# A change to a kernel

A Trainium2 kernel in raw Bass. Each change is traced through the code before it is run; then its result is given, and at the end why.

## The inputs

From the reference program:

~~~python
D_MODEL = 1024
BATCH = 1
SEQ = 1024
DEPTH = 2
CTX_LEN = 256
GRID_W = 64
D_BRANCH = D_MODEL // 2
N_EVEN = (DEPTH + 1) // 2
N_ODD = DEPTH // 2
POOL_WINDOWS = (2, 4, 8, 16)
POOL_GROUP = D_BRANCH // len(POOL_WINDOWS)
SHORT_CONV_W = 3
RWKV_HEAD = 64
RWKV_HEADS = D_BRANCH // RWKV_HEAD
D_DECAY_LORA = 32
D_AAA_LORA = 32
D_GATE_LORA = 96
CONF_CONV_W = 31
EVEN_IN = 6 * D_BRANCH
ODD_IN = 8 * D_BRANCH
NORM_EPS = 1e-6
LNX_EPS = 64e-5
CONF_LN_EPS = 1e-5
_first_inputs = first_inputs
_narrow_inputs = first_inputs
DEPTH_2 = 1
N_ATT_HEADS = 8
ATT_HEAD_DIM = 64
ATT_WIDTH = N_ATT_HEADS * ATT_HEAD_DIM
KV_LATENT = 128
IDX_HEADS = 4
IDX_DIM = 64
TOPK_MAX = 256
Q_BLOCK = 128
N_MLP_GROUPS = 8
MLP_GROUP_DIM = 64
MLP_WIDTH = N_MLP_GROUPS * MLP_GROUP_DIM
CHUNK = 128
MIX_WIDTH = ATT_WIDTH + MLP_WIDTH
D_FF = 2816
DEEPNORM_ALPHA = float((2 * DEPTH_2) ** 0.25)
DEEPNORM_BETA = float((8 * DEPTH_2) ** -0.25)
LN_EPS = 1e-5
_first_inputs_2 = second_inputs
def setup_inputs(seed=0):
    out = dict(first_inputs(seed))
    for name, value in second_inputs(seed + 1).items():
        if name != "x":
            out[name + "_2"] = value
    return out
def setup_inputs(seed=0):
    import zlib
    import numpy as np
    out = dict(_drawn_inputs(seed))
    spreads = {}
    factors = {'kv_norm_g_2': 2.745}
    for name, (base, spread) in spreads.items():
        noise = np.random.default_rng([zlib.crc32(name.encode()), seed]).standard_normal(out[name].shape)
        drawn = base * np.exp(spread * noise) if base else spread * noise
        out[name] = __import__('jax').numpy.asarray(drawn.astype(out[name].dtype))
    for name, factor in factors.items():
        out[name] = (out[name] * factor).astype(out[name].dtype)
    return out
~~~

## The kernel

This version passes the check below. Parts that the changes do not touch are left out, as marked.

~~~python
from contextlib import ExitStack, contextmanager
import concourse.bass as bass
import numpy as np
from concourse import mybir
P = 128
D = 1024
KD = D // P
SEQ = 1024
CTX = 256
T = SEQ + CTX
DB = 512
JB = DB // P
LINE = 64
PAD_T = SEQ + 2 + CTX
CTX_AT = SEQ + 2
# ... lines 16 to 19 left out
EXP_HALF = float(np.exp(-0.5))
# ... lines 21 to 23 left out
PAD_CHUNKS = [(0, 512), (512, 512), (1024, PAD_T - 1024)]
# ... lines 25 to 33 left out
VCOL = {}
# ... lines 35 to 41 left out
        self.base = 0
class Link:
    def __init__(self, eng, sem):
        self.eng, self.sem, self.loop, self.here = eng, sem, 0, 0
# ... lines 46 to 59 left out
    def end(self):
        self.sem.base += self.here
        self.here = 0
def program(nc, A):
# ... lines 64 to 68 left out
    dram = lambda name, shape: nc.dram_tensor(name, shape, fp32)
    proj_e = dram("proj_e", [24, P, T])
    proj_o = dram("proj_o", [32, P, T])
    scan_in = dram("scan_in", [8, JB, P, PAD_T])
    gate_o = dram("gate_o", [JB, P, PAD_T])
    scan_out = dram("scan_out", [2, P, JB, SEQ])
    proj_2 = dram("proj_2", [IN_TILES_2, P, SEQ])
    S_R, S_K, S_V, S_KK, S_LD0, S_A0, S_LD1, S_A1 = range(8)
    with root:
        def sb(ctx, name, shape):
            return ctx.enter_context(nc.sbuf_tensor(name, shape, fp32))
        def sem(name):
            return Sem(nc, root, name)
        PS = root.enter_context(nc.psum_tensor("PS", [P, 8 * 512], fp32))
        def bank(b, n=512, at=0):
            return PS[:, b * 512 + at:b * 512 + at + n]
# ... lines 85 to 88 left out
        head_ones = sb(root, "head_ones", [P, P])
        avg = sb(root, "avg", [P, P])
        mods = {w: [sb(root, f"mod_{w}{m}", [P, KD, 2]) for m in "sbg"] for w in "eo"}
        def v(name, j=0, n=1):
            return vec[:, VCOL[name] + j:VCOL[name] + j + n]
        dve_step, act_step, pool_step = sem("dve_step"), sem("act_step"), sem("pool_step")
        loaded = sem("loaded")
        w_loaded = [sem(f"w_loaded{s}") for s in range(2)]
        tile_done = [sem(f"tile_done{s}") for s in range(2)]
        evacuated = [sem(f"evacuated{s}") for s in range(2)]
        gated = [sem(f"gated{s}") for s in range(2)]
        stored = [sem(f"stored{s}") for s in range(2)]
# ... lines 101 to 104 left out
        slot_in = [sem(f"slot_in{s}") for s in range(2)]
        slot_free = [sem(f"slot_free{s}") for s in range(2)]
# ... lines 107 to 112 left out
            def _(pool):
                for q in credited:
                    pool.sem_inc(q.h, 1)
                    q.base += 1
                for e, i in EPS.items():
                    nc.gpsimd.memset(epsc[:, i:i + 1], e).then_inc(pool_step.h, 1)
                nc.gpsimd.memset(avg[:, :], 1.0 / D).then_inc(pool_step.h, 1)
# ... lines 120 to 152 left out
            def end(self):
                summed.base += KD - 1
                totalled.base += len(self.chunks)
                if self.squares:
                    squared.base += KD
# ... lines 158 to 176 left out
                def _(act):
                    act.wait_ge(loaded.h, 6 * 16)
                    for n, name in enumerate(("c", "c_ctx")):
                        nc.scalar.activation(cs[:, :, n], v(name, 0, 8), ACT.Silu).then_inc(act_step.h, 1)
                    for n in range(KD):
                        totals.square(act, n)
# ... lines 183 to 218 left out
        sq_done, sum_done, std_done, norm_done, mean_done, cen_done = [
            sem(n) for n in ("sq_done", "sum_done", "std_done", "norm_done", "mean_done", "cen_done")]
        def norm_stage(name, src, dst, chunks, kt, eps, centre, gain, bias, out_dram=None):
# ... lines 222 to 365 left out
            def end(self):
                high_ready.base += self.kt * len(self.chunks)
                parts_ready.base += self.kt * len(self.chunks)
# ... lines 369 to 473 left out
                    def _(sp):
                        for m in range(n_tiles):
                            ring.load(sp, m // 2, m % 2, weights_of(m))
                    if head:
                        @block.gpsimd
                        def _(pool):
                            head.on_pool(pool)
# ... lines 481 to 561 left out
                    def _(pe):
                        norm.on_pe(pe)
# ... lines 564 to 572 left out
                    def _(dve):
                        norm.centre_all(dve)
                        for c in range(len(MAIN_CHUNKS)):
                            norm.scale_chunk(dve, c)
                    @block.sync
                    def _(sp):
                        for c, (t, w) in enumerate(MAIN_CHUNKS):
                            for k in range(1, KD, 2):
                                sp.wait_ge(high_ready.h, high_ready.base + norm.count(c, k))
                                sp.dma_start(A["out"][:, k - 1:k + 1, t:t + w], xT[:, k - 1:k + 1, t:t + w])                                    .then_inc(stored[0].h, 16)
                        sp.wait_ge(stored[0].h, stored[0].base + 16 * KD)
# ... lines 584 to 609 left out
        def deepnorm_update(n, at, alpha=ALPHA):
            x = xT[:, n, 0:SEQ]
            return nc.vector.scalar_tensor_tensor(x, x, alpha, PS[:, at:at + SEQ], ALU.mult, ALU.add)
        def even_branch_stage(yT):
# ... lines 614 to 619 left out
            with ExitStack() as ctx:
# ... lines 621 to 635 left out
                with nc.Block("even_branch") as block:
# ... lines 637 to 658 left out
                    def _(act):
                        for i in range(JB):
# ... lines 661 to 664 left out
                            for n, f in enumerate((ZA, ZB)):
                                nc.scalar.activation(silus[:, n, :], tin[:, s, f, :], ACT.Silu)\
                                    .then_inc(std_done.h, 1)
                    @block.vector
                    def _(dve):
# ... lines 670 to 673 left out
                        for i, window in enumerate(POOL_WINDOWS):
                            s = i % 2
                            dve.wait_ge(slot_in[s].h, slot_in[s].base + 16 * (i // 2 + 1))
# ... lines 677 to 685 left out
                            if i:
                                dve.wait_ge(tile_done[0].h, tile_done[0].base + i)
# ... lines 688 to 691 left out
                            nc.vector.tensor_tensor(pooled[:, :], pooled[:, :], tin[:, s, U, :], ALU.subtract)\
                                .then_inc(gated[0].h, 1)
# ... lines 694 to 704 left out
                            dve.wait_ge(std_done.h, std_done.base + 2 * i + 2)
                            link(nc.vector.tensor_tensor(yT[:, JB + i, :], yT[:, JB + i, :], silus[:, 1, :], ALU.mult))
                            dve.wait_ge(tile_done[0].h, tile_done[0].base + i + 1)
                            nc.vector.scalar_tensor_tensor(yT[:, i, :], PS[:, 0:T], v("pool_scale", i), silus[:, 0, :],
                                                           ALU.mult, ALU.mult).then_inc(evacuated[0].h, 1)
                            dve.wait_ge(evacuated[0].h, evacuated[0].base + i + 1)
                            dve.sem_inc(slot_free[s].h, 1)
                        link.end()
            loaded.base += 32
            for s in range(2):
                slot_in[s].base += 32
                slot_free[s].base += 2
            gated[0].base += JB
            evacuated[0].base += JB
            tile_done[0].base += JB
# ... lines 720 to 898 stand in the diff
            LOADS = 48
            CTX_TURNS, MAIN_TURNS = CTX // P, SEQ // P
            LAST = CTX_TURNS + MAIN_TURNS - 1
# ... lines 902 to 905 left out
            M_STRICT, M_INCL, M_PAIR, M_PAIR_T, M_EYE, M_QUAD, M_LEVELS = 0, 1, 2, 3, 4, 5, 6
            T_V, T_A, T_B, T_K = range(4)
            halves = [slice(0, HALF), slice(HALF, P)]
            with ExitStack() as ctx:
# ... lines 910 to 914 left out
                cum = sb(ctx, "cum", [P, 2, JB, P])
                cex = sb(ctx, "cex", [P, 2, JB, P])
                E1 = sb(ctx, "E1", [P, 2, JB, P])
                tok = sb(ctx, "tok", [P, 4, NC, JB, P])
                plog = sb(ctx, "plog", [P, 2, 2, 2, JB, NC])
                fold = sb(ctx, "fold", [P, 2, NC, 2, JB])
# ... lines 921 to 939 left out
                S = {n: sem(n).h for n in names}
                scan_stored, scan_in_sem = stored[0], slot_in[0]
# ... lines 942 to 954 left out
                with nc.Block("scan") as block:
# ... lines 956 to 973 left out
                    def _(dve):
# ... lines 975 to 986 left out
                        def prepare(g, p):
                            dve.wait_ge(scan_in_sem.h, g * LOADS + (scan_in_sem.base + LOADS))
                            for d in range(2):
# ... lines 990 to 1010 left out
                                first, second = d, 1 - d
# ... lines 1012 to 1043 left out
                        def body(g, p, out):
# ... lines 1045 to 1049 left out
                            def decayed(dst, c, b):
                                dst = dst[:, c].rearrange("p u (q t) -> p (u q) t", q=2)
# ... lines 1052 to 1062 left out
                            def pairs(h):
                                dst = X0[:, :].rearrange("p c (h j) t -> p c h j t", h=2)[:, :, h]
# ... lines 1065 to 1072 left out
                            pairs(1).then_inc(S["masked"], 1)
# ... lines 1074 to 1076 left out
                            for lv in range(1, LEVELS + 1):
                                for c in range(NC):
# ... lines 1079 to 1085 left out
                                    else:
                                        at = M_LEVELS + 2 * (lv - 2)
# ... lines 1088 to 1117 left out
                        all_turns(body)
                        link.end()
                    @block.scalar
                    def _(act):
# ... lines 1122 to 1134 stand in the diff
                                pass
                        def body(g, p, out):
                            last = g == LAST
                            exps = [iter(()) if last else exponentials(g + 1, 1 - p, d) for d in range(2)]
                            def move(dst, src, done, n, ready):
                                act.wait_ge(S[done], n)
                                nc.scalar.activation(dst, src, ACT.Copy).then_inc(S[ready], 1)
# ... lines 1142 to 1207 left out
                    def _(pe):
                        def body(g, p, out):
# ... lines 1210 to 1250 left out
                            def spread(place, src, lhsT, rhs_, done):
                                for j, h, d in units:
                                    u, at = unit_at(j, h), halves[src(h, d)]
# ... lines 1254 to 1474 left out
                    def _(act):
                        for j in range(JB):
                            s = j % 2
                            act.wait_ge(slot_in[s].h, slot_in[s].base + 32 * (j // 2 + 1))
                            nc.scalar.activation(tin[:, s, 1], tin[:, s, 1], ACT.Sigmoid).then_inc(sq_done.h, 1)
# ... lines 1480 to 1510 left out
                    def _(sp):
                        sp.dma_start(zd[:, :, :], proj_o[ZD_AT:ZD_AT + JB].rearrange("j p t -> p j t")[:, :, 0:SEQ])\
                            .then_inc(loaded.h, 16)
                    @block.scalar
                    def _(act):
                        nc.scalar.activation(cv[:, :, :], cv[:, :, :], ACT.Silu).then_inc(act_step.h, 1)
                        act.wait_ge(loaded.h, loaded.base + 16)
                        nc.scalar.activation(zd[:, :, :], zd[:, :, :], ACT.Silu).then_inc(act_step.h, 1)
                    @block.vector
                    def _(dve):
                        dve.wait_ge(act_step.h, act_step.base + 2)
                        nc.vector.tensor_tensor(yT[:, JB:2 * JB, 0:SEQ], cv[:, :, :], zd[:, :, :], ALU.mult)\
                            .then_inc(dve_step.h, 1)
# ... lines 1524 to 1539 left out
                            def _(sp):
                                for m in range(2 * n_hid):
                                    ring.load(sp, m // 2, m % 2, w_up[2 * first + m])
                            if head:
                                @block.gpsimd
                                def _(pool):
                                    head.on_pool(pool)
# ... lines 1547 to 1633 left out
                    def _(sp):
                        sp.dma_start(z[:, :, :], proj_2[8:16].rearrange("n p t -> p n t")).then_inc(loaded.h, 16)
                        sp.dma_start(ws[:, :, :], A["gmlp_ws"]).then_inc(loaded.h, 16)
                        sp.dma_start(bs[:, :, :], A["gmlp_bs"]).then_inc(loaded.h, 16)
                        sp.dma_start(tri[:, :], A["tri"]).then_inc(loaded.h, 16)
                    @block.scalar
                    def _(act):
                        act.wait_ge(loaded.h, loaded.base + 64)
                        nc.scalar.activation(z[:, :, :].rearrange("p n t -> p (n t)"),
                                             z[:, :, :].rearrange("p n t -> p (n t)"), ACT.Gelu_apprx_tanh)\
                            .then_inc(act_step.h, 1)
                    @block.vector
                    def _(dve):
                        dve.wait_ge(loaded.h, loaded.base + 64)
                        nc.vector.tensor_tensor(ws[:, :, :], ws[:, :, :], tri[:, :].unsqueeze(1).to_broadcast([P, 8, P]),
                                                ALU.mult).then_inc(dve_step.h, 1)
# ... lines 1650 to 1692 left out
        def attention_stage(mT):
            NQ = SEQ // P
            NH = 8
            with ExitStack() as ctx:
# ... lines 1697 to 1719 left out
                    def _(dve):
                        nc.vector.memset(one_row[:, :], 1.0).then_inc(dve_step.h, 1)
# ... lines 1722 to 1746 left out
                    def _(act):
                        for h in range(NH):
                            act.wait_ge(tile_done[0].h, tile_done[0].base + h + 1)
                            s = h % 2
                            nc.scalar.activation(qabs[:, h, :], PS[:, s * 1024:s * 1024 + 1024], ACT.Copy, scale=0.125)\
                                .then_inc(act_step.h, 1)
                    @block.vector
                    def _(dve):
                        dve.wait_ge(tile_done[1].h, tile_done[1].base + 1)
                        nc.vector.tensor_copy(ctok[:, :, :].rearrange("p n c -> p (n c)"), PS[:, 2048:3072])
                        nc.vector.tensor_scalar(wis[:, :, :].rearrange("p n h -> p (n h)"), bank(6, 32), 0.5, None,
                                                ALU.mult).then_inc(dve_step.h, 1)
# ... lines 1759 to 1771 left out
                bias = sb(ctx, "bias", [P, 2, SEQ])
# ... lines 1773 to 1780 left out
                with nc.Block("attention") as block:
# ... lines 1782 to 1843 left out
                    def _(act):
# ... lines 1845 to 1854 left out
                        for b in range(NQ):
# ... lines 1856 to 1875 left out
                            for h in range(NH):
# ... lines 1877 to 1880 left out
                                nc.scalar.activation(pr[:, h % 2, 0:width], sm[:, h % 2, 0:width], ACT.Exp,
                                                     bias=nmx[:, h % 2:h % 2 + 1], accum_out=rs[:, h % 2:h % 2 + 1])\
# ... lines 1883 to 1891 left out
                    def _(dve):
# ... lines 1893 to 1938 left out
                        for b in range(NQ):
# ... lines 1940 to 1960 left out
                            for h in range(NH):
# ... lines 1962 to 1966 left out
                                nc.vector.reciprocal(ri[:, s:s + 1], rs[:, s:s + 1]).then_inc(S["a_inverse"], 1)
# ... lines 1968 to 1971 left out
        def mod_cols(w):
            scale, shift, _ = mods[w]
# ... lines 1974 to 2017 left out
        out_stage()
def constants():
    i = np.arange(P)
# ... lines 2021 to 2026 stand in the diff
    row, col = h[:, None], h[None, :]
    both = lambda m: np.concatenate([m, m.T]) * 1.0
    lower = [((row >> lv) % 2 == 1) & ((col >> lv) == (row >> lv) - 1) for lv in range(N_LEVELS)]
# ... lines 2030 to 2034 left out
    for w in POOL_WINDOWS:
        for length in (LINE, CTX):
            t = np.arange(length)
            lo, hi = np.clip(t - w // 2, 0, length), np.clip(t - w // 2 + w, 0, length)
            counts.append(1.0 / (hi - lo))
# ... lines 2040 to 2045 stand in the diff
    import concourse.bacc as bacc
    from concourse.bass_utils import run_bass_kernel_spmd
    g = {k: np.asarray(a) for k, a in inputs.items()}
    def tiles(w, order=None):
# ... lines 2050 to 2059 left out
    a["ada"] = np.concatenate([tiles(g["ada_w_e"][0]), tiles(g["ada_w_o"][0])])
    a["in_e"] = tiles(g["in_e"][0], [q * JB + i for i in range(JB) for q in range(6)])
    a["out_e"] = tiles(g["out_e"][0])
    a["pool_w"] = g["pool_w"][0].transpose(1, 0, 2)
# ... lines 2064 to 2073 stand in the diff
        a[f"ffn{n}_down"] = tiles(g[f"ffn{n}_w2_2"][0])
    w_in = g["w_in_2"][0]
    pad = np.zeros((D, IN_TILES_2 * P - w_in.shape[1]), w_in.dtype)
    a["w_in"] = tiles(np.concatenate([w_in[:, :964], pad, w_in[:, 964:]], axis=1))
# ... lines 2078 to 2080 left out
    a["gmlp_ws"] = g["gmlp_ws_2"][0].transpose(2, 0, 1)
    a["gmlp_bs"] = g["gmlp_bs_2"][0][None]
    a = {n: np.ascontiguousarray(x) for n, x in a.items()}
    a.update(constants())
# ... lines 2085 to 2092 stand in the diff
    y = r.results[0]["out"]
    return np.ascontiguousarray(y.transpose(1, 0, 2).reshape(D, SEQ).T)[None]
~~~

## The check

Each version is built for the chip and then run in the instruction-level simulator with its race detector on. The run must end, and the outputs must be finite and agree with the reference within bounds. A version can fail by a data race, a semaphore race, a deadlock, NaN or inf, wrong values, a read of memory that it has not written, or a refusal by the build. The simulator fills memory that was never written with NaN and refuses most reads of bytes that still belong to an earlier tile.

## Change 1, to the kernel above

~~~diff
--- before.py
+++ after.py
@@ -720,179 +720,250 @@
             std_done.base += 2 * JB
         def mix_stage():
             U_AT, K_AT, V_AT, R_AT = 0, 4, 8, 12
+            ZIN, ZOUT = 4, 4
+            NH = 2 * JB
             with ExitStack() as ctx:
                 um = sb(ctx, "um", [P, 3, JB, PAD_T])
-                zin = sb(ctx, "zin", [P, 2, PAD_T + 2])
-                nb = sb(ctx, "nb", [P, PAD_T])
-                zout = sb(ctx, "zout", [P, 2, PAD_T])
-                kkr = sb(ctx, "kkr", [P, PAD_T])
+                zin = sb(ctx, "zin", [P, ZIN, PAD_T + 2])
+                nb = sb(ctx, "nb", [P, 2, PAD_T])
+                zout = sb(ctx, "zout", [P, ZOUT, PAD_T])
                 sq = sb(ctx, "kk_sq", [P, PAD_T])
-                nrm = sb(ctx, "kk_norm", [P, PAD_T])
+                nrm = sb(ctx, "kk_norm", [NH, PAD_T])
                 mu_half = sb(ctx, "mu_half", [P, 24])
                 mu_rest = sb(ctx, "mu_rest", [P, 24])
-                hid = [sb(ctx, f"hid{n}", [P, PAD_T]) for n in range(3)]
-                low1 = [sb(ctx, f"low1_{n}", [P, JB, m]) for n, m in ((0, 64), (1, 64), (2, 96))]
-                low2 = [sb(ctx, f"low2_{n}", [m, DB]) for n, m in ((0, 64), (1, 64), (2, 96))]
+                hid = sb(ctx, "hid", [P, PAD_T])
+                hid_g = sb(ctx, "hid_g", [96, PAD_T])
+                low1 = sb(ctx, "low1", [P, JB, P])
+                low1_g = sb(ctx, "low1_g", [P, JB, 96])
+                low2 = sb(ctx, "low2", [P, DB])
+                low2_g = sb(ctx, "low2_g", [96, DB])
+                heads_in = sb(ctx, "heads_in", [P, JB, NH])
+                heads_out = sb(ctx, "heads_out", [NH, JB, P])
+                lout = um[:, 0:2].rearrange("p n j t -> p (n j) t")
+                kkr = um[:, 2]
                 tiles = [(U_AT + j, None, (3, 4, 5), j) for j in range(JB)]
-                for at, arr, mu in ((R_AT, S_R, 0), (K_AT, S_K, 1), (V_AT, S_V, 2)):
-                    tiles += [(at + j, arr, (mu,), j) for j in range(JB)]
-                n_z = len(tiles)
-                lows = [(n, d, j) for n in (0, 1) for d in range(2) for j in range(JB)] + [(2, 0, j) for j in range(JB)]
+                tiles += [(K_AT + j, S_K, (1,), j) for j in range(JB)]
+                for j in range(JB):
+                    tiles += [(R_AT + j, S_R, (0,), j), (V_AT + j, S_V, (2,), j)]
+                def ops_ahead(q):
+                    return sum(len(t[2]) for t in tiles[:q])
+                def loads(q):
+                    return sum(32 if tiles[p][1] != S_R else 16 for p in range(q % ZIN, q + 1, ZIN))
+                pairs = [(j, n, c) for j in range(JB) for n in range(2) for c in range(3)]
+                z_in = [sem(f"mx_z_in{s}") for s in range(ZIN)]
+                z_out = [sem(f"mx_z_out{s}") for s in range(ZOUT)]
+                names = ("mu_ready", "rested", "nb_ready", "mixed", "low_done", "hid_ready", "kk_scaled", "kk_squared",
+                         "kk_summed", "kk_root", "kk_inverse", "kk_spread", "kk_ready", "kk_stored", "pair_done",
+                         "pair_ready", "gate_done", "gate_ready", "gate_stored", "clear")
+                M = {n: sem("mx_" + n).h for n in names}
+                lo_stored = [sem(f"mx_lo_stored{k}").h for k in range(4)]
+                LOUT = (S_LD0, S_LD1, S_A0, S_A1)
                 with nc.Block("mix") as block:
                     @block.sync
                     def _(sp):
-                        for n in range(3):
-                            sp.dma_start(low1[n][:, :, :], A["low1"][n]).then_inc(loaded.h, 16)
-                            sp.dma_start(low2[n][:, :], A["low2"][n]).then_inc(loaded.h, 16)
-                        sp.wait_ge(pool_step.h, pool_step.base + 1)
+                        sp.wait_ge(M["clear"], 1)
                         for q, (at, arr, mus, j) in enumerate(tiles):
-                            s = q % 2
-                            if q >= 2:
-                                sp.wait_ge(slot_free[s].h, slot_free[s].base + q // 2)
-                            sp.dma_start(zin[:, s, 1:SEQ + 1], proj_o[at][:, 0:SEQ]).then_inc(slot_in[s].h, 16)
-                            if arr == S_R:
-                                continue
-                            sp.dma_start(zin[:, s, CTX_AT + 1:CTX_AT + CTX + 1], proj_o[at][:, SEQ:T])\
-                                .then_inc(slot_in[s].h, 16)
+                            s = q % ZIN
+                            if q >= ZIN:
+                                sp.wait_ge(M["mixed"], ops_ahead(q - ZIN + 1))
+                            sp.dma_start(zin[:, s, 1:SEQ + 1], proj_o[at][:, 0:SEQ]).then_inc(z_in[s].h, 16)
+                            if arr != S_R:
+                                sp.dma_start(zin[:, s, CTX_AT + 1:CTX_AT + CTX + 1], proj_o[at][:, SEQ:T])\
+                                    .then_inc(z_in[s].h, 16)
+                            if q == 0:
+                                for x, name in ((low1, "low1"), (low1_g, "low1_g"), (heads_in, "heads_in"),
+                                                (heads_out, "heads_out")):
+                                    sp.dma_start(x[:, :, :], A[name]).then_inc(loaded.h, 16)
+                                sp.dma_start(low2[:, :], A["low2"]).then_inc(loaded.h, 16)
+                                sp.dma_start(low2_g[:, :], A["low2_g"]).then_inc(loaded.h, 16)
                     @block.gpsimd
                     def _(pool):
-                        nc.gpsimd.memset(zin[:, :, :], 0.0).then_inc(pool_step.h, 1)
-                    def z_arrived(eng, q):
-                        n = [32 if tiles[p][1] != S_R else 16 for p in range(q % 2, q + 1, 2)]
-                        eng.wait_ge(slot_in[q % 2].h, slot_in[q % 2].base + sum(n))
+                        nc.gpsimd.memset(zin[:, :, :], 0.0).then_inc(M["clear"], 1)
+                    def mixed_to(q, n):
+                        at, arr, mus, j = tiles[q]
+                        return um[:, n, j, :] if arr is None else zout[:, (q - JB) % ZOUT, :]
+                    @block.scalar
+                    def _(act):
+                        def rest(q):
+                            at, arr, mus, j = tiles[q]
+                            s = q % ZIN
+                            if q == 0:
+                                act.wait_ge(M["mu_ready"], 2)
+                            act.wait_ge(z_in[s].h, z_in[s].base + loads(q))
+                            if q >= JB + ZOUT:
+                                o = (q - JB) % ZOUT
+                                act.wait_ge(z_out[o].h, z_out[o].base + 16 * ((q - JB) // ZOUT))
+                                if q < 2 * JB + ZOUT:
+                                    act.wait_ge(M["kk_scaled"], q - JB - ZOUT + 1)
+                            for n, mu in enumerate(mus):
+                                nc.scalar.activation(mixed_to(q, n), zin[:, s, 1:PAD_T + 1], ACT.Copy,
+                                                     scale=mu_rest[:, mu * 4 + j:mu * 4 + j + 1])\
+                                    .then_inc(M["rested"], 1)
+                        def keep(q):
+                            at, arr, mus, j = tiles[q]
+                            o = (q - JB) % ZOUT
+                            act.wait_ge(M["mixed"], ops_ahead(q + 1))
+                            act.dma_start(scan_in[arr, j], zout[:, o, :]).then_inc(z_out[o].h, 16)
+                        def pair(i):
+                            j, n, c = pairs[i]
+                            t, w = PAD_CHUNKS[c]
+                            b = 2 * (i % 2)
+                            act.wait_ge(M["pair_done"], 2 * i + 2)
+                            for d in range(2):
+                                slot = (j % 2) * 4 + 2 * n + d
+                                if j >= 2 and c == 0:
+                                    act.wait_ge(lo_stored[j % 2 * 2 + n], 32 * (j // 2))
+                                nc.scalar.activation(lout[:, slot, t:t + w], bank(b + d, w), ACT.Sigmoid,
+                                                     bias=v(("w0", "a0")[n], d * 4 + j)).then_inc(M["pair_ready"], 1)
+                            if c == 2:
+                                act.wait_ge(M["pair_ready"], 2 * i + 2)
+                                for d in range(2):
+                                    act.dma_start(scan_in[LOUT[2 * n + d], j], lout[:, (j % 2) * 4 + 2 * n + d, :])\
+                                        .then_inc(lo_stored[j % 2 * 2 + n], 16)
+                        for q in range(2 * JB):
+                            rest(q)
+                        for n, (lo, hi, f) in enumerate(((0, 64, ACT.Tanh), (64, P, ACT.Copy))):
+                            act.wait_ge(M["low_done"], 3)
+                            nc.scalar.activation(hid[lo:hi, :], PS[lo:hi, 0:PAD_T], f).then_inc(M["hid_ready"], 1)
+                        nc.scalar.activation(hid_g[:, :], PS[0:96, 1536:1536 + PAD_T], ACT.Sigmoid)\
+                            .then_inc(M["hid_ready"], 1)
+                        for j in range(JB):
+                            keep(JB + j)
+                            act.wait_ge(M["kk_scaled"], j + 1)
+                            if j:
+                                act.wait_ge(M["kk_summed"], j)
+                            nc.scalar.activation(sq[:, :], kkr[:, j, :], ACT.Square).then_inc(M["kk_squared"], 1)
+                        for q in range(2 * JB, 2 * JB + 2):
+                            rest(q)
+                        act.wait_ge(M["kk_summed"], JB)
+                        nc.scalar.activation(nrm[:, :], PS[0:NH, 4 * 512:4 * 512 + PAD_T], ACT.Sqrt)\
+                            .then_inc(M["kk_root"], 1)
+                        for j in range(JB):
+                            for i in range(6 * j, 6 * j + 6):
+                                pair(i)
+                                if i % 6 == 2:
+                                    for q in (2 * JB + 2 * j, 2 * JB + 2 * j + 1):
+                                        keep(q)
+                                    if j + 1 < JB:
+                                        for q in (2 * JB + 2 * j + 2, 2 * JB + 2 * j + 3):
+                                            rest(q)
+                            act.wait_ge(M["kk_ready"], j + 1)
+                            act.dma_start(scan_in[S_KK, j], kkr[:, j, :]).then_inc(M["kk_stored"], 16)
+                        for j in range(JB):
+                            act.wait_ge(M["gate_ready"], 3 * j + 3)
+                            act.dma_start(gate_o[j], zout[:, j, :]).then_inc(M["gate_stored"], 16)
+                        act.wait_ge(M["gate_stored"], 16 * JB)
+                        act.wait_ge(M["kk_stored"], 16 * JB)
+                        for k in range(4):
+                            act.wait_ge(lo_stored[k], 32 * JB // 2)
+                        for o in range(ZOUT):
+                            act.wait_ge(z_out[o].h, z_out[o].base + 16 * 3)
                     @block.vector
                     def _(dve):
-                        link = Link(dve, dve_step)
-                        link(nc.vector.tensor_scalar(mu_half[:, :], v("rwkv_mu", 0, 24), 0.5, None, ALU.mult))
-                        link(nc.vector.tensor_scalar(mu_rest[:, :], v("rwkv_mu", 0, 24), -1.0, 1.0, ALU.mult, ALU.add))
-                        zq = kq = 0
-                        for q, (at, arr, mus, j) in enumerate(tiles):
-                            s = q % 2
-                            z_arrived(dve, q)
-                            link(nc.vector.tensor_tensor(nb[:, :], zin[:, s, 0:PAD_T], zin[:, s, 2:PAD_T + 2], ALU.add))
+                        nc.vector.tensor_scalar(mu_half[:, :], v("rwkv_mu", 0, 24), 0.5, None, ALU.mult)\
+                            .then_inc(M["mu_ready"], 1)
+                        nc.vector.tensor_scalar(mu_rest[:, :], v("rwkv_mu", 0, 24), -1.0, 1.0, ALU.mult, ALU.add)\
+                            .then_inc(M["mu_ready"], 1)
+                        dve.wait_ge(M["mu_ready"], 2)
+                        def mix(q):
+                            at, arr, mus, j = tiles[q]
+                            s = q % ZIN
+                            dve.wait_ge(z_in[s].h, z_in[s].base + loads(q))
+                            if q >= 2:
+                                dve.wait_ge(M["mixed"], ops_ahead(q - 1))
+                            nc.vector.tensor_tensor(nb[:, q % 2, :], zin[:, s, 0:PAD_T], zin[:, s, 2:PAD_T + 2], ALU.add)\
+                                .then_inc(M["nb_ready"], 1)
+                            dve.wait_ge(M["nb_ready"], q + 1)
                             for n, mu in enumerate(mus):
-                                col = mu * 4 + j
-                                if arr is None:
-                                    o = um[:, n, j, :]
-                                else:
-                                    o = zout[:, zq % 2, :]
-                                    if zq >= 2:
-                                        dve.wait_ge(stored[zq % 2].h, stored[zq % 2].base + 16 * (zq // 2))
-                                link(nc.vector.tensor_scalar(o, zin[:, s, 1:PAD_T + 1], mu_rest[:, col:col + 1], None,
-                                                             ALU.mult))
-                                nc.vector.scalar_tensor_tensor(o, nb[:, :], mu_half[:, col:col + 1], o, ALU.mult,
-                                                               ALU.add).then_inc(norm_done.h, 1)
-                            done = norm_done.base + min(q + 1, JB) * 3 + max(q + 1 - JB, 0)
-                            dve.wait_ge(norm_done.h, done)
-                            dve.sem_inc(slot_free[s].h, 1)
-                            if arr is not None:
-                                if arr == S_K:
-                                    if kq:
-                                        dve.wait_ge(gated[1].h, gated[1].base + 16 * kq)
-                                    nc.vector.tensor_scalar(kkr[:, :], o, v("k_k", j), None, ALU.mult)\
-                                        .then_inc(mean_done.h, 1)
-                                    dve.wait_ge(std_done.h, std_done.base + kq + 1)
-                                    link(nc.vector.tensor_scalar(nrm[:, :], nrm[:, :], 1e-12, None, ALU.max))
-                                    link(nc.vector.reciprocal(nrm[:, :], nrm[:, :]))
-                                    nc.vector.tensor_tensor(kkr[:, :], kkr[:, :], nrm[:, :], ALU.mult)\
-                                        .then_inc(cen_done.h, 1)
-                                    dve.wait_ge(cen_done.h, cen_done.base + kq + 1)
-                                    kq += 1
-                                zq += 1
-                        for m, (n, d, j) in enumerate(lows[:8]):
-                            dve.wait_ge(sum_done.h, sum_done.base + m + 1)
-                            nc.vector.tensor_scalar(zout[:, m % 2, :], zout[:, m % 2, :], -EXP_HALF, None, ALU.mult)\
-                                .then_inc(gated[0].h, 1)
-                        link.end()
-                    @block.scalar
-                    def _(act):
-                        for n, f in enumerate((ACT.Tanh, ACT.Copy, ACT.Sigmoid)):
-                            m = (64, 64, 96)[n]
-                            act.wait_ge(tile_done[0].h, tile_done[0].base + n + 1)
-                            nc.scalar.activation(hid[n][0:m, :], PS[0:m, 0:PAD_T], f).then_inc(evacuated[0].h, 1)
-                        zq = kq = 0
-                        for q, (at, arr, mus, j) in enumerate(tiles[JB:]):
-                            act.wait_ge(norm_done.h, norm_done.base + 3 * JB + q + 1)
-                            act.dma_start(scan_in[arr, j], zout[:, zq % 2, :]).then_inc(stored[zq % 2].h, 16)
-                            zq += 1
-                            if arr == S_K:
-                                act.wait_ge(mean_done.h, mean_done.base + kq + 1)
-                                nc.scalar.activation(sq[:, :], kkr[:, :], ACT.Square).then_inc(sq_done.h, 1)
-                                act.wait_ge(tile_done[1].h, tile_done[1].base + kq + 1)
-                                nc.scalar.activation(nrm[:, :], PS[:, 1536:1536 + PAD_T], ACT.Sqrt)\
-                                    .then_inc(std_done.h, 1)
-                                act.wait_ge(cen_done.h, cen_done.base + kq + 1)
-                                act.dma_start(scan_in[S_KK, j], kkr[:, :]).then_inc(gated[1].h, 16)
-                                kq += 1
-                        for m, (n, d, j) in enumerate(lows):
-                            s = m % 2
-                            act.wait_ge(tile_done[s].h, tile_done[s].base + (3 if s == 0 else 4) + m // 2 + 1)
-                            act.wait_ge(stored[s].h, stored[s].base + 16 * (6 + m // 2))
-                            o = zout[:, s, :]
-                            x = PS[:, s * 1536:s * 1536 + PAD_T]
-                            if n == 2:
-                                nc.scalar.activation(o, x, ACT.Copy).then_inc(sum_done.h, 1)
-                                dst = gate_o[j]
-                            else:
-                                nc.scalar.activation(o, x, ACT.Sigmoid, bias=v(("w0", "a0")[n], d * 4 + j))\
-                                    .then_inc(sum_done.h, 1)
-                                dst = scan_in[(S_LD0, S_LD1, S_A0, S_A1)[n * 2 + d], j]
-                            act.wait_ge(sum_done.h, sum_done.base + m + 1)
-                            if n == 0:
-                                act.wait_ge(gated[0].h, gated[0].base + m + 1)
-                            act.dma_start(dst, o).then_inc(stored[s].h, 16)
-                        for s in range(2):
-                            act.wait_ge(stored[s].h, stored[s].base + 16 * 16)
-                        act.wait_ge(gated[1].h, gated[1].base + 16 * JB)
+                                o = mixed_to(q, n)
+                                dve.wait_ge(M["rested"], ops_ahead(q) + n + 1)
+                                nc.vector.scalar_tensor_tensor(o, nb[:, q % 2, :], mu_half[:, mu * 4 + j:mu * 4 + j + 1],
+                                                               o, ALU.mult, ALU.add).then_inc(M["mixed"], 1)
+                        for q in range(JB):
+                            mix(q)
+                        for q in range(JB, 2 * JB):
+                            j = q - JB
+                            mix(q)
+                            dve.wait_ge(M["mixed"], ops_ahead(q + 1))
+                            dve.wait_ge(M["low_done"], 3)
+                            nc.vector.tensor_scalar(kkr[:, j, :], zout[:, j, :], v("k_k", j), None, ALU.mult)\
+                                .then_inc(M["kk_scaled"], 1)
+                        for q in (2 * JB, 2 * JB + 1):
+                            mix(q)
+                        dve.wait_ge(M["kk_root"], 1)
+                        nc.vector.tensor_scalar(nrm[:, :], nrm[:, :], 1e-12, None, ALU.max).then_inc(M["kk_root"], 1)
+                        dve.wait_ge(M["kk_root"], 2)
+                        nc.vector.reciprocal(nrm[:, :], nrm[:, :]).then_inc(M["kk_inverse"], 1)
+                        for j in range(JB):
+                            if j:
+                                for q in (2 * JB + 2 * j, 2 * JB + 2 * j + 1):
+                                    mix(q)
+                            dve.wait_ge(M["kk_spread"], j + 1)
+                            nc.vector.tensor_tensor(kkr[:, j, :], kkr[:, j, :], PS[:, 4 * 512:4 * 512 + PAD_T], ALU.mult)\
+                                .then_inc(M["kk_ready"], 1)
+                        for j in range(JB):
+                            dve.wait_ge(z_out[j].h, z_out[j].base + 16 * 3)
+                            for c, (t, w) in enumerate(PAD_CHUNKS):
+                                dve.wait_ge(M["gate_done"], 3 * j + c + 1)
+                                nc.vector.tensor_copy(zout[:, j, t:t + w], bank(6 + (3 * j + c) % 2, w))\
+                                    .then_inc(M["gate_ready"], 1)
                     @block.tensor
                     def _(pe):
                         pe.wait_ge(loaded.h, loaded.base + 96)
-                        pe.wait_ge(norm_done.h, norm_done.base + 3 * JB)
-                        for n, m in enumerate((64, 64, 96)):
-                            if n:
-                                pe.wait_ge(evacuated[0].h, evacuated[0].base + n)
-                            for t, w in PAD_CHUNKS:
-                                for k in range(JB):
-                                    last = nc.tensor.matmul(PS[0:m, t:t + w], low1[n][:, k, :], um[:, n, k, t:t + w],
-                                                            start=k == 0, stop=k == JB - 1)
-                            last.then_inc(tile_done[0].h, 1)
-                        for kq in range(JB):
-                            pe.wait_ge(sq_done.h, sq_done.base + kq + 1)
-                            if kq:
-                                pe.wait_ge(std_done.h, std_done.base + kq)
-                            for t, w in PAD_CHUNKS:
-                                last = nc.tensor.matmul(PS[:, 1536 + t:1536 + t + w], head_ones[:, :], sq[:, t:t + w],
-                                                        start=True, stop=True)
-                            last.then_inc(tile_done[1].h, 1)
-                        pe.wait_ge(evacuated[0].h, evacuated[0].base + 3)
-                        pe.wait_ge(std_done.h, std_done.base + JB)
-                        for m, (n, d, j) in enumerate(lows):
-                            s = m % 2
-                            if m >= 2:
-                                pe.wait_ge(sum_done.h, sum_done.base + m - 1)
-                            lo, hi = (32 * d, 32 * d + 32) if n < 2 else (0, 96)
-                            for t, w in PAD_CHUNKS:
-                                last = nc.tensor.matmul(PS[:, s * 1536 + t:s * 1536 + t + w],
-                                                        low2[n][lo:hi, j * P:j * P + P], hid[n][lo:hi, t:t + w],
-                                                        start=True, stop=True)
-                            last.then_inc(tile_done[s].h, 1)
+                        for j in range(JB):
+                            pe.wait_ge(M["mixed"], 3 * j + 3)
+                            for c, (t, w) in enumerate(PAD_CHUNKS):
+                                for n in range(2):
+                                    lo = 64 * n
+                                    nc.tensor.matmul(PS[lo:lo + 64, t:t + w], low1[:, j, lo:lo + 64],
+                                                     um[:, n, j, t:t + w], start=j == 0, stop=j == JB - 1,
+                                                     skip_group_check=True)
+                            for c, (t, w) in enumerate(PAD_CHUNKS):
+                                last = nc.tensor.matmul(PS[0:96, 1536 + t:1536 + t + w], low1_g[:, j, :],
+                                                        um[:, 2, j, t:t + w], start=j == 0, stop=j == JB - 1,
+                                                        skip_group_check=True)
+                                if j == JB - 1:
+                                    last.then_inc(M["low_done"], 1)
+                        pe.wait_ge(M["hid_ready"], 3)
+                        for j in range(JB):
+                            pe.wait_ge(M["kk_squared"], j + 1)
+                            for c, (t, w) in enumerate(PAD_CHUNKS):
+                                last = nc.tensor.matmul(PS[0:NH, 4 * 512 + t:4 * 512 + t + w], heads_in[:, j, :],
+                                                        sq[:, t:t + w], start=j == 0, stop=j == JB - 1,
+                                                        skip_group_check=True)
+                            last.then_inc(M["kk_summed"], 1)
+                        def pair(i):
+                            j, n, c = pairs[i]
+                            t, w = PAD_CHUNKS[c]
+                            if i >= 2:
+                                pe.wait_ge(M["pair_ready"], 2 * i - 2)
+                            for d in range(2):
+                                at = 64 * n + 32 * d
+                                nc.tensor.matmul(bank(2 * (i % 2) + d, w), low2[at:at + 32, j * P:j * P + P],
+                                                 hid[at:at + 32, t:t + w], start=True, stop=True)\
+                                    .then_inc(M["pair_done"], 1)
+                        def spread(j):
+                            if j == 0:
+                                pe.wait_ge(M["kk_inverse"], 1)
+                            else:
+                                pe.wait_ge(M["kk_ready"], j)
+                            for c, (t, w) in enumerate(PAD_CHUNKS):
+                                last = nc.tensor.matmul(PS[:, 4 * 512 + t:4 * 512 + t + w], heads_out[:, j, :],
+                                                        nrm[:, t:t + w], start=True, stop=True)
+                            last.then_inc(M["kk_spread"], 1)
+                        for j in range(JB):
+                            for i in range(6 * j, 6 * j + 6):
+                                pair(i)
+                            spread(j)
+                        pe.wait_ge(M["kk_ready"], JB)
+                        for j in range(JB):
+                            for c, (t, w) in enumerate(PAD_CHUNKS):
+                                g = 3 * j + c
+                                if g >= 2:
+                                    pe.wait_ge(M["gate_ready"], g - 1)
+                                nc.tensor.matmul(bank(6 + g % 2, w), low2_g[:, j * P:j * P + P], hid_g[:, t:t + w],
+                                                 start=True, stop=True).then_inc(M["gate_done"], 1)
             loaded.base += 96
-            pool_step.base += 1
-            for s in range(2):
-                slot_in[s].base += 32 * (JB // 2) + 16 * (JB // 2) + 32 * JB
-                slot_free[s].base += n_z // 2
-                stored[s].base += 16 * (3 * JB // 2 + len(lows) // 2)
-            tile_done[0].base += 3 + len(lows) // 2
-            tile_done[1].base += JB + len(lows) // 2
-            evacuated[0].base += 3
-            norm_done.base += 3 * JB + 3 * JB
-            mean_done.base += JB
-            std_done.base += JB
-            cen_done.base += JB
-            sq_done.base += JB
-            gated[1].base += 16 * JB
-            gated[0].base += 8
-            sum_done.base += len(lows)
         def scan_stage():
             NC = P // HALF
             BANKS_FREED = 5
@@ -1122,13 +1193,13 @@
                         link = Link(act, act_step)
                         def exponentials(g, p, d):
                             act.wait_ge(S["cum_ready"], g * 2 + (d + 1))
-                            link(nc.scalar.activation(E1[:, d], cex[:, d], ACT.Exp))
+                            link(nc.scalar.activation(E1[:, d], cex[:, d], ACT.Exp, scale=-EXP_HALF))
                             yield
-                            link(nc.scalar.activation(cex[:, d], cum[:, d], ACT.Exp))
+                            link(nc.scalar.activation(cex[:, d], cum[:, d], ACT.Exp, scale=-EXP_HALF))
                             yield
-                            nc.scalar.activation(cum[:, d], cum[:, d], ACT.Exp, scale=-1.0)
+                            nc.scalar.activation(cum[:, d], cum[:, d], ACT.Exp, scale=EXP_HALF)
                             yield
-                            nc.scalar.activation(fold[:, p, :, d], fold[:, p, :, d], ACT.Exp)\
+                            nc.scalar.activation(fold[:, p, :, d], fold[:, p, :, d], ACT.Exp, scale=-EXP_HALF)\
                                 .then_inc(S["exp_ready"], 1)
                         for d in range(2):
                             for _ in exponentials(0, 0, d):
@@ -2021,6 +2092,9 @@
     same_head = (i[:, None] // 64 == i[None, :] // 64)
     before = (i[:, None] < i[None, :])
     eye = np.eye(P)
+    heads = np.zeros((P, JB, 2 * JB))
+    for j in range(JB):
+        heads[i, j, 2 * j + i // 64] = 1
     reset = np.ones((P, JB, P))
     reset[:, :, 0::HALF] = 0
     h = np.arange(HALF)
@@ -2040,6 +2114,7 @@
     counts = np.concatenate(counts).reshape(1, JB, LINE + CTX)
     f = lambda a: np.ascontiguousarray(np.asarray(a, np.float32))
     return {"ident": f(eye), "ones": f(np.ones((P, P))), "head_ones": f(same_head), "tri": f(before + eye),
+            "heads_in": f(heads), "heads_out": f(heads.transpose(2, 1, 0)),
             "neg": f(np.where(before, NEG, 0.0)), "reset": f(reset), "masks": f(np.stack(masks, axis=1)),
             "inv_count": f(np.broadcast_to(counts, (P, JB, LINE + CTX)))}
 def kernel(**inputs):
@@ -2064,10 +2139,9 @@
     a["in_o"] = tiles(g["in_o"][0], [q * JB + i for q in (0, 2, 3, 1, 4, 5, 6, 7) for i in range(JB)])
     a["out_o"] = tiles(g["out_o"][0])
     by_k = lambda w: w.reshape(-1, P, w.shape[-1]).transpose(1, 0, 2)
-    for n, (first, second) in enumerate((("w1", "w2"), ("a1", "a2"))):
-        a[f"low1_{n}"] = by_k(np.concatenate([g[first][0, 0], g[first][0, 1]], axis=1))
-        a[f"low2_{n}"] = np.concatenate([g[second][0, 0], g[second][0, 1]], axis=0)
-    a["low1_2"], a["low2_2"] = by_k(g["g1"][0]), g["g2"][0]
+    a["low1"] = by_k(np.concatenate([g[n][0, d] for n in ("w1", "a1") for d in range(2)], axis=1))
+    a["low2"] = np.concatenate([g[n][0, d] for n in ("w2", "a2") for d in range(2)], axis=0)
+    a["low1_g"], a["low2_g"] = by_k(g["g1"][0]), g["g2"][0]
     for n in (1, 2):
         up = [tiles(g[f"ffn{n}_w{m}_2"][0]) for m in (1, 3)]
         a[f"ffn{n}_up"] = np.stack(up, axis=1).reshape(2 * KF, P, KD, P)
@@ -2085,8 +2159,6 @@
     nc = bacc.Bacc("TRN2", target_bir_lowering=False, num_devices=1)
     fp32 = mybir.dt.float32
     A = {n: nc.dram_tensor("in_" + n, x.shape, fp32, kind="ExternalInput").ap() for n, x in a.items()}
-    A["low1"] = [A[f"low1_{n}"] for n in range(3)]
-    A["low2"] = [A[f"low2_{n}"] for n in range(3)]
     A["out"] = nc.dram_tensor("out", (P, KD, SEQ), fp32, kind="ExternalOutput").ap()
     program(nc, A)
     r = run_bass_kernel_spmd(nc, [{"in_" + n: x for n, x in a.items()}], core_ids=[0])
~~~

### Trace

**Step 1, the hunks in order.**
- `mix_stage` buffers: `zin` and `zout` go to 4 slots, `nb` to 2, `nrm` to 8 rows. `hid` and `low1`/`low2` are merged for w and a. `lout` and `kkr` become views of `um`.
- `mix_stage` semaphores and streams: 32 new semaphores, and all five instruction streams rewritten. The old base updates go, except `loaded.base += 96`.
- `scan_stage` exponentials: scales become ±EXP_HALF.
- `constants`: adds `heads`, exported as `heads_in` and `heads_out`.
- Host packing: `low1`, `low2`, `low1_g`, `low2_g`. The `A["low1"]` lists are removed.

**Step 2, input slots.** Tiles 0–3 are U (3 ops each), 4–7 K, then R0, V0, R1, V1 up to 15. Is a `zin` slot refilled too early?
- q=4 waits `mixed >= ops_ahead(1)` = 3. q=8 waits `ops_ahead(5)` = 13. q=15 waits `ops_ahead(12)` = 20.
- A `mixed` increment comes after `nb_ready` (the DVE read) and `rested` (the ACT read), so both readers have finished.
- `loads(8)` = 32+32+16 = 80, and `loads(15)` = 128. Every wait is for the full total of the loads issued on that slot.
- Pad columns 0, 1025, 1026 and 1283 come from the memset, ordered by `sp.wait_ge(M["clear"], 1)`. An R tile leaves older finite values in its context part. No unwritten read.

**Step 3, mixing.** `nb[:, q % 2]` is rewritten after `ops_ahead(q - 1)`, which means tile q-2 is finished. `mu_rest` is awaited by ACT through `mu_ready` 2 at q=0, and by DVE before `mix`. Each scalar_tensor_tensor waits for `rested` at `ops_ahead(q)+n+1`, its own ACT write. Copy takes a `[P,1]` scale, and the Trainium skill says ACTIVATE accepts scale as a per-partition pointer operand.

**Step 4, `zout` reuse.** Slot o = (q-4)%4.
- q=8 waits `z_out[0] >= 16`, the store by `keep(4)`, and `kk_scaled >= 1`, the DVE read of that slot.
- q=11 waits `z_out[3] >= 16` and `kk_scaled >= 4`.
- q=12 waits `z_out[0] >= 32`, the store by `keep(8)`.
- A slot never has two stores in flight, because each rest waits for the one before.
- The gate copies wait for 48 = three stores. Closed.

**Step 5, low-rank sums in PSUM.** For j=0..3 PE waits `mixed` 3, 6, 9, 12.
- w goes to partitions 0–63 and a to 64–127 of banks 0–2. g goes to partitions 0–95 of banks 3–5.
- Does the second `start` in one bank clear the first group? The Trainium skill puts the zero region at the bank times the quadrants written. Here those are quadrants 0–1 against 2–3, so the groups are independent.
- These are two column tiles of one bank with full K, not different row tiles.
- `low_done` reaches 3 only on the last g matmuls, and matmuls complete in program order, so every `um` read is over.
- DVE waits for that before writing `kkr[:, j]` = `um[:,2,j]`. ACT waits for it before `hid`, and therefore before `lout`.
- PE waits `hid_ready` 3 before reusing any bank.

**Step 6, norms.** `heads_in[:, j, :]` sends partition i to row 2j + i//64.
- The four matmuls accumulate into 8 rows of banks 4–6, with start at j=0. Other rows add zero.
- `sq` is reused only after `kk_summed >= j`.
- The root, clamp and reciprocal go through `kk_root` 1, `kk_root` 2 and `kk_inverse` 1. The two incrementers of `kk_root` are ordered by the DVE's wait for 1.
- `heads_out` is `[8, JB, 128]`, so K=8 spreads each row back to its 64 partitions.
- `spread(0)` waits `kk_inverse`, so the root's read of banks 4–6 is finished. `spread(j)` waits `kk_ready >= j`, the DVE read.

**Step 7, pairs.** i runs 0..23 over banks 2(i%2)+d.
- i=2 waits `pair_ready` 2, the two reads of i=0. i=23 waits 44, all reads through i=21.
- Operands start at partitions 0, 32, 64 and 96, with K=32. Is 96 legal? The Trainium skill lists 0/32/64/96 for row tiles. Within one pair each d has its own bank, so its two row tiles do not share one; across pairs the `pair_ready` wait orders them.
- `lout` slot (j%2)*4+2n+d is rewritten at j=2 after `lo_stored >= 32`, both stores of j=0. The last total is 64 = `32 * JB // 2`.
- The store waits `pair_ready >= 2i+2`, which covers all three chunks.

**Step 8, can the engines block each other?**
- ACT runs rest 0–7. Loads 4–7 need only tiles 0–3 mixed.
- DVE stops in tile 4 for `low_done`, which PE gives after `mixed` 12 and the six weight loads. Those are issued right after q=0 and total 96.
- ACT's K loop needs `mixed` and `kk_scaled` from DVE and `kk_summed` from PE. PE needs `hid_ready`, which ACT has already given.
- rest(8), rest(9) feed `mix` 8, 9, after which DVE waits for the root.
- At i=2 ACT does `keep(8)`, `keep(9)`, already mixed, then rest(10), rest(11). Those loads need tiles 6 and 7. Pairs 3–5 follow, then `spread(0)`, `kk_ready` 1, and DVE mixes 10, 11.
- At i=8 `keep(10)` waits on that mix. rest(12) and rest(13) need tiles 8 and 9 mixed, which is done.
- At i=14 rest(14) needs tile 10, which is done. At i=20 only `keep(14)`, `keep(15)` remain. No cycle.

**Step 9, gate.** PE begins after `kk_ready` 4, so bank 6 is free. g alternates banks 6 and 7, with g>=2 waiting `gate_ready` g-1. ACT stores slot j after 3j+3. The final waits cover gates, kk, the low outputs and `z_out` 48.

**Step 10, values.**
- `LOUT` is LD0, LD1, A0, A1, indexed 2n+d, matching the old mapping. Concatenation by n then d puts the second weights at rows 64n+32d, as the matmul reads them.
- LD is now a bare sigmoid. Its factor moves into all four exponentials, including the inverse, where -1.0 becomes `scale=EXP_HALF` because the old LD carried the minus.
- The lines forming `cum`, `cex` and `fold` are left out. The factor moves through them exactly if they are linear, which the names suggest but the printed lines do not prove.

**Step 11, space and counts.** The stage grows from 127,880 to 143,408 bytes per partition, with about 208 KiB usable. The root allocations are partly left out, so no total can be formed. The 32 extra semaphores are set against the 256 on the core, of which some are reserved, and the existing count is also not printed. The dropped base updates belong to increments that are gone. New host names all have matching loads.

**Step 12, weighing.** No fault was met. The riskiest new access is ACT writing `lout` over `um`, and DVE writing `kkr` there. Both are closed by `wait_ge(M["low_done"], 3)`. Residual doubt lies in unseen scan lines, space, and the builder's acceptance of partition 96. The forecast is a pass.

Verdict before the run: it passes the check (chance of passing: 83 in 100).

### Result

The version passed the check. It also gave the right result on a Trainium2 chip.

## Why change 1 passed

A near version failed with a semaphore race:

~~~text
SemaphoreRace: Activation (I-6196) waits for semaphore $163 mx_lo_stored >= 64, which can be met by Activation (I-6154) (incremented it to 48), Activation (I-6155) (incremented it to 64) and also by Activation (I-6190) (incremented it to 112), Activation (I-6191) (incremented it to 128): on hardware the wait may pass after either.
~~~

From that version to this one:

~~~diff
--- before.py
+++ after.py
@@ -755,6 +755,7 @@
                 names = ("mu_ready", "rested", "nb_ready", "mixed", "low_done", "hid_ready", "kk_scaled", "kk_squared",
                          "kk_summed", "kk_root", "kk_inverse", "kk_spread", "kk_ready", "kk_stored", "pair_done",
-                         "pair_ready", "lo_stored", "gate_done", "gate_ready", "gate_stored", "clear")
+                         "pair_ready", "gate_done", "gate_ready", "gate_stored", "clear")
                 M = {n: sem("mx_" + n).h for n in names}
+                lo_stored = [sem(f"mx_lo_stored{k}").h for k in range(4)]
                 LOUT = (S_LD0, S_LD1, S_A0, S_A1)
                 with nc.Block("mix") as block:
@@ -812,5 +813,5 @@
                                 slot = (j % 2) * 4 + 2 * n + d
                                 if j >= 2 and c == 0:
-                                    act.wait_ge(M["lo_stored"], 64 * (j - 1))
+                                    act.wait_ge(lo_stored[j % 2 * 2 + n], 32 * (j // 2))
                                 nc.scalar.activation(lout[:, slot, t:t + w], bank(b + d, w), ACT.Sigmoid,
                                                      bias=v(("w0", "a0")[n], d * 4 + j)).then_inc(M["pair_ready"], 1)
@@ -819,5 +820,5 @@
                                 for d in range(2):
                                     act.dma_start(scan_in[LOUT[2 * n + d], j], lout[:, (j % 2) * 4 + 2 * n + d, :])\
-                                        .then_inc(M["lo_stored"], 16)
+                                        .then_inc(lo_stored[j % 2 * 2 + n], 16)
                         for q in range(2 * JB):
                             rest(q)
@@ -854,5 +855,6 @@
                         act.wait_ge(M["gate_stored"], 16 * JB)
                         act.wait_ge(M["kk_stored"], 16 * JB)
-                        act.wait_ge(M["lo_stored"], 64 * JB)
+                        for k in range(4):
+                            act.wait_ge(lo_stored[k], 32 * JB // 2)
                         for o in range(ZOUT):
                             act.wait_ge(z_out[o].h, z_out[o].base + 16 * 3)
~~~

The easiest place to break is ACT's reuse of `lout`. The slot depends on `j % 2`, so the Sigmoid at j=2 overwrites bytes that the j=0 stores may still be reading.

The near version counted every store on one `lo_stored` and waited for `64 * (j - 1)`, which is 64 at j=2. The four stores of j=0 total 64, but the four of j=1 are already issued and can carry the count to 128. The message names that: the wait for 64 can be met by increments to 48 and 64, or by those to 112 and 128. The waiting I-6196 is likely the first `lout` write of j=2.

Here `lo_stored[j % 2 * 2 + n]` separates parity and n. At j=2, n=0, semaphore 0 has had only the two j=0 stores, so `32 * (j // 2)` = 32 is everything issued on it. The j=1 stores use semaphores 2 and 3. The last wait, `32 * JB // 2` = 64, is again the full total.

The deciding rule is in the message and on the DMA skill page: completions of DMAs in flight on one semaphore can fill the count for an earlier one, and the page advises one semaphore per in-flight slot. A stale or overwritten store in the near version on a chip is not run.

The trace in hindsight. The forecast was right. Step 7 decided it: 32 covers "both stores of j=0" and 64 is the last total. It did not say why the j=1 stores cannot meet that wait, and step 12 named `low_done` over `um` as the riskiest place instead. Steps 10 and 11 rested on left-out lines: the linearity of `cum`, `cex` and `fold`, the space and the semaphore total. The pass settles that the build accepted space, semaphores and the start at partition 96, and that the values agree; the chip run also gave the right result.

To carry over. When stores from alternating buffers are made asynchronous, list every DMA already issued on the semaphore at each reuse wait. The awaited count must be their full total, which separate semaphores per buffer parity and n gave here, unless the increments left out are ordered after the counted ones.
